# A change to a kernel

A Trainium2 kernel in Tile. Each change is traced through the code before it is run; then its result is given, and at the end why.

## The inputs

From the reference program:

~~~python
D_MODEL = 1024
BATCH = 1
SEQ = 512
DEPTH = 2
D_MIX = 2 * D_MODEL
GROUP_W = D_MIX // 4
CHUNK = 128
Q_BLOCK = 128
ROPE_THETA = 10000.0
EPS = 1e-6
NEG_INF = -1e30
RET_HEADS = 4
RET_DK = 64
RET_DV = GROUP_W // RET_HEADS
DIFF_HEADS = 4
DIFF_DK = 64
DIFF_DV = GROUP_W // DIFF_HEADS
SSD_HEAD_DIM = 64
SSD_HEADS = GROUP_W // SSD_HEAD_DIM
SSD_GROUPS = 2
SSD_STATE = 128
SSD_CONV = 4
SSD_XBC = GROUP_W + 2 * SSD_GROUPS * SSD_STATE
MLSTM_HEADS = 4
MLSTM_DH = GROUP_W // MLSTM_HEADS
MLSTM_CONV = 4
RET_COLS = 2 * RET_HEADS * RET_DK + 2 * GROUP_W
DIFF_COLS = 4 * GROUP_W
SSD_COLS = SSD_XBC + SSD_HEADS + GROUP_W
MLSTM_COLS = 2 * GROUP_W + GROUP_W + GROUP_W + 2 * MLSTM_HEADS + GROUP_W
IN_COLS = RET_COLS + DIFF_COLS + SSD_COLS + MLSTM_COLS
kernel_name = 'hymba_style_retention_diffattn_ssd_mlstm'
_first_inputs = setup_inputs
_narrow_inputs = setup_inputs
~~~

The reference program's inputs, by name, type and shape:

~~~text
x: float32 [1, 512, 1024]
norm_w: float32 [2, 1024]
w_in: float32 [2, 1024, 7696]
w_out: float32 [2, 2048, 1024]
diff_lambda: float32 [2, 4, 64]
diff_norm_w: float32 [2, 128]
ssd_conv_w: float32 [2, 4, 1024]
ssd_conv_b: float32 [2, 1024]
ssd_dt_bias: float32 [2, 8]
ssd_a_log: float32 [2, 8]
ssd_d: float32 [2, 8]
ssd_norm_w: float32 [2, 512]
mlstm_conv_w: float32 [2, 4, 1024]
mlstm_conv_b: float32 [2, 1024]
mlstm_gate_b: float32 [2, 8]
mlstm_norm_w: float32 [2, 512]
final_norm_w: float32 [1024]
~~~

## The kernel

This version passes the check below. Parts that the changes do not touch are left out, as marked.

~~~python
import math
import heapq
from contextlib import ExitStack
import numpy as np
import concourse.bass as bass
import concourse.tile as tile
from concourse import bass_utils, mybir
from concourse._compat import with_exitstack
F32 = mybir.dt.float32
F32R = mybir.dt.float32r
BF16 = mybir.dt.bfloat16
AF = mybir.ActivationFunctionType
ALU = mybir.AluOpType
AX = mybir.AxisListType
P = 128
S = 512
D = 1024
NT = S // P
KD = D // P
DEPTH = 2
GW = 512
EPS = 1e-6
NEG = -1e30
RQ, RV, RZ = 0, 512, 1024
DQ, DK, DV, DZ = 1536, 2048, 2560, 3072
XS, BC, DT, SZ = 3584, 4096, 4608, 4616
MQ, MK, MV, MO, MG, MZ = 5128, 5640, 6152, 6664, 7176, 7184
BLOCKS = [("mv", MV), ("mo", MO), ("mq", MQ), ("mk", MK), ("mz", MZ),
          ("dq", DQ), ("dk", DK), ("dv", DV), ("dz", DZ),
          ("xs", XS), ("bc", BC), ("sz", SZ),
          ("rqk", RQ), ("rv", RV), ("rz", RZ)]
BIDX = {n: i for i, (n, _) in enumerate(BLOCKS)}
GROUPS = {"r": 0, "d": 1, "s": 2, "m": 3}
R_DNW, R_SNW, R_MNW, R_GB, R_AL, R_SD, R_LAM = 0, 128, 640, 1152, 1168, 1176, 1184
R_W = 1184
ORDER = ["mv", "gates", "mq", "mk", "mlstm", "mo", "mz", "dk", "dq", "diff", "dv", "dz", "m", "xs", "bc", "ssd", "d",
         "rqk", "sz", "rv", "rz", "ret", "s", "r"]
QS = 4
W = {'norm': 9.0, 'g1': 1.5, 'g2': 7.3, 'g3': 1.8, 'g4': 10.4, 'mB': 1.8, 'mC': 1.3, 'mN': 5.0, 'mF': 9.6, 'sB': 10.2,
     'sN': 0.0, 'sF': 6.1, 'rC': 2.3, 'rN': 0.0, 'rF': 9.8, 'dT': 9.14, 'dN': 1.0, 'dM': 3.0, 'dV': 6.68, 'dF': 15.46,
     'm0': 5.3, 's0': 8.8, 'dT1': 0.6, 'dN1': 1.0, 'hp': 100, 'he': 100, 'hr': 50, 'hd': 50, 'dS': 4.7, 'dQ': 6.0,
     'ha': 50}
C_ID, C_TRI, C_TRIL, C_DEC, C_QW, C_KW, C_CC, C_SS, C_SG, C_CD = (
    0, 128, 256, 384, 896, 1152, 1156, 1668, 2180, 2196)
C_W = 2198
def _consts():
    c = np.zeros((P, C_W), np.float32)
    i = np.arange(P)
    c[:, C_ID:C_ID + P] = np.eye(P)
    c[:, C_TRI:C_TRI + P] = i[:, None] <= i[None, :]
    c[:, C_TRIL:C_TRIL + P] = np.where(i[:, None] >= i[None, :], 0.0, NEG)
    log_g = np.log(1.0 - np.exp2(-5.0 - np.arange(4)))
    rel = i[None, :] - i[:, None]
# ... lines 54 to 64 left out
    c[:, C_CC:C_CC + S] = np.tile(cos.T, (4, 1))
    c[:, C_SS:C_SS + S] = np.tile(np.concatenate([-sin.T, sin.T], 0), (2, 1))
# ... lines 67 to 69 left out
class Trunk:
    def __init__(self, ctx, tc, aps, dbg=None):
# ... lines 72 to 74 left out
        mk = lambda n, b, **k: ctx.enter_context(tc.tile_pool(name=n, bufs=b, **k))
        self.cp = mk("cp", 1)
        self.pool = mk("pool", 1)
        self.ps = mk("ps", 1, space=bass.MemoryType.PSUM)
        self.banks = [(0.0, b) for b in range(8)]
        self.bank = {}
        self.n = 0
        self.clk = 0.0
        self.heap = []
        self.done = set()
    def mm(self, out, lhsT, rhs, start=True, stop=True, share=1.0, **kw):
        n = 1
        for d in rhs.shape[1:]:
            n *= d
        self.clk += max(n, 64 if lhsT.dtype == F32 else 256) / 2400.0 * (4 if lhsT.dtype == F32 else 1) * share
        self.nc.tensor.matmul(out, lhsT=lhsT, rhs=rhs, start=start, stop=stop, **kw)
    def tr(self, out, src, ident=None):
        self.clk += 0.107
        self.nc.tensor.transpose(out, src, self.ident if ident is None else ident)
    def later(self, delay, fn):
        self.n += 1
        heapq.heappush(self.heap, (self.clk + delay, self.n, fn))
    def spawn(self, gen, delay=0.0):
        def step():
            for w in gen:
                self.later(w, step)
                return
        self.later(delay, step)
    def due(self):
        while self.heap and self.heap[0][0] <= self.clk:
            heapq.heappop(self.heap)[2]()
    def drive(self, filler):
        for w in filler:
            self.due()
            if w == "wait":
                assert self.heap
                t, _, fn = heapq.heappop(self.heap)
                self.clk = max(self.clk, t)
                fn()
        while self.heap:
            t, _, fn = heapq.heappop(self.heap)
            self.clk = max(self.clk, t)
            fn()
    def wait(self, key):
        while key not in self.done:
            yield "wait"
    def t(self, tag, shape, dt=F32, bufs=None):
        self.n += 1
        return self.pool.tile(shape, dt, tag=tag, name=f"{tag}_{self.n}", bufs=bufs)
    def pg(self):
        return self.t("w", [P, 512], bufs=7)
    def ev(self):
        return self.t("e", [P, 512], bufs=4)
    def sm(self, shape, dt=F32, tag=None, bufs=8):
        w = int(np.prod(shape[1:]))
        tag = tag or ("s4" if w <= 8 else "s64")
        return self.t(tag, shape, dt, bufs=bufs)
    def psum(self, tag="S"):
        self.n += 1
        _, b = heapq.heappop(self.banks)
        p = self.ps.tile([P, 512], F32, tag=f"b{b}", name=f"ps{tag}_{self.n}", bufs=1)
        self.bank[id(p)] = p, b
        return p
    def free(self, *ps):
        for p in ps:
            q, b = self.bank.pop(id(p))
            assert q is p
            heapq.heappush(self.banks, (self.clk, b))
    def setup(self):
        nc = self.nc
        self.h = [self.cp.tile([P, D], F32, name=f"h{t}") for t in range(NT)]
        for half in range(2):
            hs = slice(half * 512, (half + 1) * 512)
            nc.sync.dma_start(out=self.h[0][:, hs], in_=self.x[0:P, hs])
        self.load_nw(0, nc.sync)
        cst = self.cp.tile([P, C_W], F32, name="cst")
        nc.sync.dma_start(out=cst[:, 0:P], in_=self.cst[:, 0:P])
        self.rest = lambda: nc.sync.dma_start(out=cst[:, P:], in_=self.cst[:, P:])
        self.c = lambda o, w, p=P: cst[:p, o:o + w]
        self.ident = self.c(C_ID, P)
        self.ones = self.cp.tile([P, P], F32, name="ones")
        nc.vector.memset(self.ones, 1.0)
        p = self.psum()
        for _ in range(12):
            self.mm(p[:, 0:P], lhsT=self.ones, rhs=self.ones)
        self.free(p)
        self.nhalf = self.cp.tile([P, 8], F32, name="nhalf")
        nc.vector.memset(self.nhalf, -0.5)
        self.zrow = self.cp.tile([4, P], F32, name="zrow")
        nc.vector.memset(self.zrow, 0.0)
    def setup2(self):
        nc = self.nc
        self.cap = self.cp.tile([P, P], F32, name="cap")
        nc.vector.tensor_scalar(self.cap, self.c(C_TRI, P), 1.0, -NEG, ALU.subtract, ALU.mult)
        self.mlow = self.c(C_TRIL, P)
    def rsqrt(self, out, m, n):
        self.nc.gpsimd.tensor_tensor(out=out, in0=m, in1=self.nhalf[:, :n], op=ALU.pow)
    def bc(self, ap, n):
        return ap.unsqueeze(2).to_broadcast([ap.shape[0], ap.shape[1], n])
    def norm_stats(self, t, cuts=(0, 512, D)):
# ... lines 175 to 178 left out
        for i in range(n):
# ... lines 180 to 184 left out
            if i < n - 1:
                nc.vector.tensor_scalar(m, ms[:, i:i + 1], e, None, ALU.add)
                e = m
            else:
                nc.vector.tensor_scalar(m, ms[:, i:i + 1], e, 1.0 / D, ALU.add, ALU.mult)
        r = self.sm([P, 1])
        self.rsqrt(r, m, 1)
        return r
    def load_nw(self, l, eng):
        self.nw = [self.t("bcm", [P, 512], bufs=2) for _ in range(2)]
        for half in range(2):
            eng.dma_start(out=self.nw[half],
                          in_=self.nrm[l:l + 1, half * 512:(half + 1) * 512].to_broadcast([P, 512]))
    def params(self, l):
        nc = self.nc
        self.l = l
        if l:
            self.load_nw(l, nc.scalar)
        self.loads(l)
        self.spawn(self.params2(l), 12.0)
    def loads(self, l):
        nc = self.nc
        rows = self.t("rows", [P, R_W], bufs=1)
        nc.sync.dma_start(out=rows, in_=self.rows[l:l + 1, 0:R_W].to_broadcast([P, R_W]))
        lam = self.t("w", [P, 256], bufs=7)
        nc.sync.dma_start(out=lam, in_=self.rows[l:l + 1, R_LAM:R_LAM + 256].to_broadcast([P, 256]))
        cv = self.t("cv", [P, 2, 8, 5], bufs=2)
        nc.sync.dma_start(out=cv, in_=self.convp[l])
        self.prm = rows, lam, cv
# ... lines 214 to 236 left out
    def norm_in(self):
        self.uh = self.t("uh", [P, KD, S], F32R, bufs=1)
        self.ul = self.t("ul", [P, KD, S], F32R, bufs=1)
# ... lines 240 to 264 left out
    def split_half(self, raw, j, vector=False):
        nc = self.nc
        hi = self.t("whi", [P, 512], F32R, bufs=10)
        lo = self.t("wlo", [P, 512], F32R, bufs=10)
        with self.tc.high_priority(W["hp"]):
            (nc.vector.tensor_copy if vector else nc.scalar.copy)(out=hi, in_=raw)
            eng = nc.vector if j else nc.gpsimd
            eng.tensor_tensor(out=lo, in0=raw, in1=hi.bitcast(F32), op=ALU.subtract)
        return hi, lo
    def split_w(self, src, g):
        raw = self.t("raw", [P, 2, 512], bufs=2)
        self.nc.sync.dma_start(out=raw, in_=src)
        return [self.split_half(raw[:, j, :], 1) for j in range(2)]
    def load_block(self, name):
        b = BIDX[name]
        return [q for g in range(4) for q in self.split_w(self.win[self.l, b, :, 2 * g:2 * g + 2, :], g)]
    def start(self, evac):
        nc = self.nc
        E = mybir.EngineType
        b = BIDX["mv"]
        w = []
        def run(g, n=None):
            for i, _ in enumerate(g):
                if n and i == n - 1:
                    return
        with self.tc.manual_schedule(engines={E.Activation, E.DVE, E.Pool, E.SP}):
# ... lines 291 to 311 left out
            first = [(int(x[1]), ("hl".index(x[0]),)) for x in hl.split()]
            pr = [self.proj_tok("mv", evac, w, (t,), None if t else first) for t in range(NT)]
            run(n[0], 3)
            split(0, 1)
# ... lines 316 to 341 left out
    def steps_of(self, tiles, staggered):
        h = KD // 2 if staggered else KD
        for i, t in enumerate(tiles):
            if not i:
                yield from ((t, k) for k in range(h))
            for k in range(h, KD):
                yield t, k
                if i + 1 < len(tiles):
                    yield tiles[i + 1], k - h
            if not staggered and i + 1 < len(tiles):
                yield from ((tiles[i + 1], k) for k in range(KD))
    def proj_tok(self, name, evac, w=None, toks=range(NT), order=None):
        w = w or self.load_block(name)
        steps = [(t, k, parts) for t in toks for k, parts in order] if order else \
                [(t, k, (0, 1)) for t, k in self.steps_of(list(toks), name != "mv")]
        banks, n = {}, {}
        for t, k, parts in steps:
            if t not in banks:
                yield from self.wait(("u", self.l, t))
                banks[t] = self.psum("pj")
                n[t] = 0
            p = banks[t]
            ts_ = slice(t * P, (t + 1) * P)
            for part in parts:
                for u in (self.uh,) if part else (self.uh, self.ul):
                    n[t] += 1
                    self.mm(p, lhsT=u[:, k, ts_], rhs=w[k][part], start=(n[t] == 1), stop=(n[t] == 3 * KD))
            yield
            if n[t] == 3 * KD:
                evac(t, p)
                self.free(p)
                self.done.add((name, self.l, t))
    def proj_feat(self, name, evac):
        w = self.load_block(name)
        banks = {}
        for f, k in self.steps_of(range(4), True):
            p = banks[f] if k else banks.setdefault(f, self.psum("pj"))
            fs = slice(f * P, (f + 1) * P)
            hi, lo = w[k][0][:, fs], w[k][1][:, fs]
            self.mm(p, lhsT=hi, rhs=self.uh[:, k, :], start=(k == 0), stop=False)
            self.mm(p, lhsT=hi, rhs=self.ul[:, k, :], start=False, stop=False)
            self.mm(p, lhsT=lo, rhs=self.uh[:, k, :], start=False, stop=(k == KD - 1))
            yield
            if k == KD - 1:
                evac(f, p)
                self.free(p)
    def ev_silu(self, dst, tag, bufs, nwt=None):
        nc = self.nc
        def f(t, p):
            th = self.ev()
            nc.scalar.activation(th, p, AF.Tanh, scale=0.5)
            z = self.t(tag, [P, 512], bufs=bufs)
            nc.vector.scalar_tensor_tensor(z, th, 1.0, p, ALU.add, ALU.mult)
            if nwt is not None:
                nwt(z)
            dst.append(z)
        return f
    def ev_tanh(self, dst):
        def f(t, p):
            z = self.t("z", [P, 512], bufs=8)
            self.nc.scalar.activation(z, p, AF.Tanh, scale=0.5)
            dst.append(z)
        return f
    def ev_v(self, dst):
        def f(t, p):
            v = self.t("v", [P, 4, 129], bufs=4)
            vf = v.rearrange("p a b -> p (a b)")[:, 0:512]
            self.nc.scalar.copy(out=vf, in_=p)
            dst.append(vf)
        return f
    def ev_vaug(self, dst):
        def f(t, p):
            v = self.t("v", [P, 4, 129], bufs=4)
            self.nc.gpsimd.memset(v[:, :, 128:129], 1.0)
            self.nc.scalar.copy(out=v[:, :, 0:128], in_=p.rearrange("p (a b) -> p a b", a=4))
            dst.append(v)
        return f
    def ev_conv(self, dst, which, f0, last=None):
        nc = self.nc
        def f(j, p):
            w = self.cvh[:, which, f0 + j, :]
            acc = self.ev()
            with self.tc.high_priority(W["he"]):
                if j == last:
                    x = self.ev()
                    nc.scalar.copy(out=x, in_=p)
                    p = x
                nc.scalar.activation(acc, p, AF.Identity, scale=w[:, 3:4], bias=w[:, 4:5])
                for s in (1, 2, 3):
                    nc.vector.scalar_tensor_tensor(acc[:, s:], p[:, 0:S - s], w[:, 3 - s:4 - s], acc[:, s:],
                                                   ALU.mult, ALU.add)
            th = self.ev()
            nc.scalar.activation(th, acc, AF.Tanh)
            o = self.t("ft", [P, 512], bufs=11)
            nc.vector.scalar_tensor_tensor(o, th, 1.0, acc, ALU.add, ALU.mult)
            dst.append(o)
        return f
    def ev_rope(self, sink, scale=1.0):
        nc = self.nc
        def f(j, p):
            x = self.ev()
            with self.tc.high_priority(W["hr"]):
                for q in range(4):
                    o = q ^ 1
                    nc.scalar.activation(x[q * 32:q * 32 + 32, :], p[o * 32:o * 32 + 32, :], AF.Copy, scale=scale)
                r = self.t("ft", [P, 512], bufs=11)
                nc.vector.scalar_tensor_tensor(r, p, scale, self.c(C_CC, S), ALU.mult, ALU.mult)
            nc.gpsimd.tensor_tensor(out=x, in0=x, in1=self.c(C_SS, S), op=ALU.mult)
            nc.vector.tensor_tensor(out=r, in0=r, in1=x, op=ALU.add)
            sink(j, r)
        return f
    def tr4(self, srcs):
        p = self.psum()
        for j, s in enumerate(srcs):
            self.tr(p[:, j * P:(j + 1) * P], s)
        return p
    def finish_mix(self, mix):
        nc = self.nc
        p = self.tr4([mix[:, j * P:(j + 1) * P] for j in range(4)])
        mh = self.t("mh", [P, 512], F32R, bufs=4)
        ml = self.t("ml", [P, 512], F32R, bufs=4)
        nc.scalar.copy(out=mh, in_=p)
        nc.vector.tensor_tensor(out=ml, in0=p, in1=mh.bitcast(F32), op=ALU.subtract)
        self.free(p)
        return mh, ml
    def out_proj(self, g, mixt, tok_outer=False, after=None, cut=False, heads=False):
        nc = self.nc
        gi = GROUPS[g]
        w = [[x for q in range(2) for x in self.split_w(self.wout[self.l, gi, half, :, 2 * q:2 * q + 2, :], 2 * half + q)]
             for half in range(2)]
        l = self.l
        order = [(t, hf) for t in range(NT) for hf in range(2)] if tok_outer else \
                [(t, hf) for hf in range(2) for t in range(NT)]
        for t, hf in order:
            if hf == 0 or not tok_outer:
                yield from self.wait((g, l, t))
            m = lambda t, k: [x[:, t * P:(t + 1) * P] for x in mixt[k]] if heads else \
                [x[:, k * P:(k + 1) * P] for x in mixt[t]]
            cuts = self.cuts if cut and t == NT - 1 else (0, 512, D)
            for c0, c1 in zip(cuts, cuts[1:]):
                if c0 // 512 != hf:
                    continue
                bank = self.psum("pj")
                p = bank[:, 0:c1 - c0]
                cs = slice(c0 - hf * 512, c1 - hf * 512)
                for k in range(4):
                    hi, lo = w[hf][k]
                    mh, ml = m(t, k)
                    self.mm(p, lhsT=mh, rhs=hi[:, cs], start=(k == 0), stop=False)
                    self.mm(p, lhsT=ml, rhs=hi[:, cs], start=False, stop=False)
                    self.mm(p, lhsT=mh, rhs=lo[:, cs], start=False, stop=(k == 3))
                    yield
                hs = self.h[t][:, c0:c1]
                nc.vector.tensor_tensor(out=hs, in0=p, in1=hs, op=ALU.add)
                self.free(bank)
            if tok_outer and hf == 1:
                self.spawn(after(t))
    def gates_w(self):
        nc = self.nc
        raw = self.t("graw", [P, KD, 16], bufs=1)
        nc.scalar.dma_start(out=raw, in_=self.wg[self.l])
        wg = self.t("gw", [P, KD, 32], F32R, bufs=1)
        nc.scalar.copy(out=wg[:, :, 0:16], in_=raw)
        nc.vector.tensor_tensor(out=wg[:, :, 16:32], in0=raw, in1=wg[:, :, 0:16].bitcast(F32), op=ALU.subtract)
        self.wg_ = wg
    def gates(self):
        nc = self.nc
        if self.l:
# ... lines 510 to 517 left out
        nc.scalar.copy(out=gf, in_=p[0:32, :])
        self.free(p)
        yield W["g1"]
        pt = self.psum()
        for t in range(NT):
# ... lines 523 to 526 left out
        nc.vector.tensor_tensor(out=x, in0=pt[:, 0:64].rearrange("p (t j) -> p t j", t=NT),
                                in1=self.rw(R_GB, 16).unsqueeze(1).to_broadcast([P, NT, 16]), op=ALU.add)
        self.free(pt)
        ax = s()
        nc.vector.scalar_tensor_tensor(ax, x, -1.0, x, ALU.mult, ALU.max)
# ... lines 532 to 549 left out
        nc.vector.tensor_tensor(out=a[:, :, 0:8], in0=dt, in1=self.aneg.unsqueeze(1).to_broadcast([P, NT, 8]),
                                op=ALU.mult)
        yield W["g2"]
        pc = self.psum()
        af = a.rearrange("p t j -> p (t j)")
# ... lines 555 to 607 left out
        nc.sync.dma_start(out=self.gdr, in_=grow)
        yield W["g4"]
        pm = self.psum()
        for t in range(NT):
            self.tr(pm[:, t * 96:(t + 1) * 96], mr[:, t * P:(t + 1) * P], self.ident[0:96, 0:96])
        mt = self.t("mt", [P, NT, 96], bufs=1)
        nc.vector.tensor_copy(out=mt, in_=pm[:, 0:384].rearrange("p (t j) -> p t j", t=NT))
        self.free(pm)
        g16 = lambda: self.t("g16", [P, NT, 4], bufs=6)
        self.al, self.mu = al, mt[:, :, 32:36]
# ... lines 618 to 628 left out
        nc.scalar.activation(q3, q3, AF.Exp)
        self.done.add(("gates", self.l))
    def emit(self, l, t, g, mix, dst):
        if g in self.dbg:
            self.nc.sync.dma_start(out=self.dbg[g][l, t * P:(t + 1) * P, :], in_=mix)
        dst.append(self.finish_mix(mix))
        self.done.add((g, l, t))
    def bcast(self, src, n, t, tag, bufs):
        b = self.t(tag, [P, n, P], bufs=bufs)
        self.nc.sync.dma_start(out=b, in_=src[:, t * P:(t + 1) * P].unsqueeze(0).to_broadcast([P, n, P]))
        return b
    def pause(self, key):
        while key not in self.done:
            yield 0.4
    def mlstm(self, v, th, zs, q, k, res):
# ... lines 644 to 646 left out
        st = None
        yield from self.pause(("gates", l))
        for t in range(NT):
            ts_ = slice(t * P, (t + 1) * P)
            gb = self.bcast(self.gdr, 4, t, "bcm", 2)
            if t:
# ... lines 653 to 655 left out
                for h in range(4):
                    nc.gpsimd.tensor_tensor(out=qw[:, h * P:(h + 1) * P], in0=qw[:, h * P:(h + 1) * P],
                                            in1=q[h][:, ts_], op=ALU.mult)
            w = self.pg()
            for h in range(4):
                nc.vector.scalar_tensor_tensor(w[:, h * P:(h + 1) * P], gb[:, h, :], self.al[:, t, h:h + 1], self.cap,
                                               ALU.add, ALU.min)
            nc.scalar.activation(w, w, AF.Exp)
            s = self.psum("S")
            for h in range(4):
                self.mm(s[:, h * P:(h + 1) * P], lhsT=k[h][:, ts_], rhs=q[h][:, ts_])
            pt = self.pg()
            nc.vector.scalar_tensor_tensor(pt, s, sc, w, ALU.mult, ALU.mult)
            self.free(s)
            if t < NT - 1:
                kt = self.tr4([k[h][:, ts_] for h in range(4)])
                kw = self.pg()
                nc.vector.scalar_tensor_tensor(kw.rearrange("p (h d) -> p h d", h=4),
                                               kt.rearrange("p (h d) -> p h d", h=4), sc,
                                               self.bc(self.ws[:, t, :], P), ALU.mult, ALU.mult)
                self.free(kt)
            yield W["mB"]
            yield from self.pause(("mo", l, t))
            num = [self.psum("acc"), self.psum("acc")]
            for h in range(4):
                o = num[h // 2][:, (h % 2) * 129:(h % 2) * 129 + 129]
                self.mm(o, lhsT=pt[:, h * P:(h + 1) * P], rhs=v[t][:, h, :], start=True, stop=(t == 0))
                if t:
                    self.mm(o, lhsT=qw[:, h * P:(h + 1) * P], rhs=st[:, h, :], start=False, stop=True)
            if t < NT - 1:
                yield W["mC"]
                cu = [self.psum("S"), self.psum("S")]
                ns = self.t("state", [P, 4, 129], bufs=2)
                co = [cu[h // 2][:, (h % 2) * 129:(h % 2) * 129 + 129] for h in range(4)]
                for h in range(4):
                    self.mm(co[h], lhsT=kw[:, h * P:(h + 1) * P], rhs=v[t][:, h, :])
                for h in range(4):
                    if t == 0:
                        nc.scalar.copy(out=ns[:, h, :], in_=co[h])
                    else:
                        nc.vector.scalar_tensor_tensor(ns[:, h, :], st[:, h, :], self.cdm[:, t, h:h + 1], co[h],
                                                       ALU.mult, ALU.add)
                self.free(*cu)
                st = ns
            nv = [n[:, 0:258].rearrange("p (h e) -> p h e", h=2) for n in num]
            den = self.sm([P, 4])
            for j in range(2):
                nc.scalar.activation(den[:, 2 * j:2 * j + 2], nv[j][:, :, 128], AF.Abs)
            g = self.pg()
            for j in range(2):
                nc.vector.scalar_tensor_tensor(g[:, j * 256:(j + 1) * 256].rearrange("p (h e) -> p h e", h=2),
                                               th[t][:, j * 256:(j + 1) * 256].rearrange("p (h e) -> p h e", h=2),
                                               1.0, nv[j][:, :, 0:128], ALU.add, ALU.mult)
            self.free(*num)
            r = self.sm([P, 4])
            nc.vector.tensor_tensor(out=r, in0=den, in1=self.em[:, t, :], op=ALU.max)
            nc.vector.reciprocal(out=r, in_=r)
            bs = self.sm([P, 4, 6], tag="bs", bufs=2)
            mv = self.sm([P, 4, 2])
            for h in range(4):
                nc.vector.bn_stats(out=bs[:, h, :], in_=g[:, h * P:(h + 1) * P])
            for h in range(4):
                nc.vector.bn_aggr(out=mv[:, h, :], in_=bs[:, h, :])
            f = self.sm([P, 4])
            nc.vector.scalar_tensor_tensor(f, r, 0.25, r, ALU.mult, ALU.mult)
            nc.vector.tensor_tensor(out=f, in0=f, in1=mv[:, :, 1], op=ALU.mult)
# ... lines 722 to 724 left out
            nc.vector.scalar_tensor_tensor(f2, f2, 0.25, r, ALU.mult, ALU.mult)
            for h in range(4):
                hs = slice(h * P, (h + 1) * P)
                nc.vector.tensor_scalar(g[:, hs], g[:, hs], mv[:, h, 0:1], f2[:, h:h + 1], ALU.subtract, ALU.mult)
            self.spawn(self.fin_m(t, g, zs, res, l))
            yield W["mN"]
    def fin_m(self, t, g, zs, res, l):
        yield from self.pause(("mz", l, t))
        mix = self.pg()
        self.nc.gpsimd.tensor_tensor(out=mix, in0=g, in1=zs[t], op=ALU.mult)
        yield W["mF"]
        self.emit(l, t, "m", mix, res)
    def fin(self, l, t, g, mix, res, zs, key, w):
        yield from self.pause((key, l, t))
        self.nc.gpsimd.tensor_tensor(out=mix, in0=mix, in1=zs[t], op=ALU.mult)
        yield w
        self.emit(l, t, g, mix, res)
    def ssd(self, xs, bm, cm, zs, res):
        nc = self.nc
        l = self.l
        st = None
        b8 = lambda ap: self.bc(ap, 64)
        v8 = lambda ap: ap.rearrange("p (h d) -> p h d", h=8)
        for t in range(NT):
            ts_ = slice(t * P, (t + 1) * P)
            ab = [self.bcast(self.adr[g * 4:g * 4 + 4, :], 4, t, "bcm", 2) for g in range(2)]
            px = self.tr4([xs[j][:, ts_] for j in range(4)])
            xt = self.pg()
            nc.scalar.copy(out=xt, in_=px)
            self.free(px)
            xdt = self.pg()
            nc.gpsimd.tensor_tensor(out=v8(xdt), in0=v8(xt), in1=b8(self.dt_[:, t, :]), op=ALU.mult)
            cb = self.psum("S")
            for g in range(2):
                self.mm(cb[:, g * P:(g + 1) * P], lhsT=bm[g][:, ts_], rhs=cm[g][:, ts_])
            es = []
            for g in range(2):
                e = self.pg()
                for j in range(4):
                    h = g * 4 + j
                    nc.vector.scalar_tensor_tensor(e[:, j * P:(j + 1) * P], ab[g][:, j, :], self.ncs[:, t, h:h + 1],
                                                   self.cap, ALU.add, ALU.min)
                nc.scalar.activation(e, e, AF.Exp)
                ev = e.rearrange("p (h l) -> p h l", h=4)
                nc.vector.tensor_tensor(out=ev, in0=ev,
                                        in1=cb[:, g * P:(g + 1) * P].unsqueeze(1).to_broadcast([P, 4, P]),
                                        op=ALU.mult)
                es.append(e)
            self.free(cb)
            if t < NT - 1:
                pb = self.tr4([bm[g][:, ts_] for g in range(2)])
                bt = self.t("bt", [P, 256], bufs=2)
                nc.scalar.copy(out=bt, in_=pb[:, 0:256])
                self.free(pb)
                xds = self.pg()
                nc.gpsimd.tensor_tensor(out=v8(xds), in0=v8(xdt), in1=b8(self.ds[:, t, :]), op=ALU.mult)
            yd = self.pg()
            nc.gpsimd.tensor_tensor(out=v8(yd), in0=v8(xt), in1=b8(self.rw(R_SD, 8)), op=ALU.mult)
            yield W["sB"]
            y = self.psum("acc")
            for h in range(8):
                self.mm(y[:, h * 64:(h + 1) * 64], lhsT=es[h // 4][:, (h % 4) * P:(h % 4 + 1) * P],
                        rhs=xdt[:, h * 64:(h + 1) * 64])
            if t:
# ... lines 789 to 792 left out
                nc.vector.tensor_tensor(out=v8(y2), in0=v8(yo), in1=b8(self.ea[:, t, :]), op=ALU.mult)
                self.free(yo)
                nc.gpsimd.tensor_tensor(out=yd, in0=yd, in1=y2, op=ALU.add)
            if t < NT - 1:
                cu = self.psum("S")
# ... lines 798 to 802 left out
                if t == 0:
                    nc.scalar.copy(out=ns, in_=cu)
                else:
                    nc.gpsimd.tensor_tensor(out=v8(ns), in0=v8(st), in1=b8(self.cd[:, t, :]), op=ALU.mult)
                    nc.vector.tensor_tensor(out=ns, in0=cu, in1=ns, op=ALU.add)
                self.free(cu)
                st = ns
            nc.vector.tensor_tensor(out=yd, in0=y, in1=yd, op=ALU.add)
            self.free(y)
            self.spawn(self.fin_s(t, yd, zs, res, l))
            yield W["sN"]
    def fin_s(self, t, yd, zs, res, l):
        nc = self.nc
        yield from self.pause(("sz", l, t))
        nc.vector.tensor_tensor(out=yd, in0=yd, in1=zs[t], op=ALU.mult)
        ms = self.sm([P, 1])
        junk = self.t("e", [P, 512], BF16, bufs=4)
# ... lines 820 to 823 left out
        self.rsqrt(f, m, 1)
        mix = self.pg()
        nc.vector.tensor_scalar(f, f, 0.5, None, ALU.mult)
        nc.vector.scalar_tensor_tensor(mix, yd, f, self.rw(R_SNW, 512), ALU.mult, ALU.mult)
        yield W["sF"]
        self.emit(l, t, "s", mix, res)
    def retention(self, qk, v, zs, res):
        nc = self.nc
        l = self.l
        st = None
        v4 = lambda ap: ap.rearrange("p (h d) -> p h d", h=4)
        hr = lambda h: slice((h % 2) * 64, (h % 2) * 64 + 64)
        hc = lambda h: slice((h // 2) * P, (h // 2 + 1) * P)
        for t in range(NT):
            ts_ = slice(t * P, (t + 1) * P)
            if t:
                qw = self.t("cbs", [P, 256], bufs=1)
                for j in range(2):
                    nc.gpsimd.tensor_tensor(out=qw[:, j * P:(j + 1) * P], in0=qk[j][:, ts_],
                                            in1=self.c(C_QW + j * P, P), op=ALU.mult)
            s = [self.psum("S"), self.psum("S")]
            for h in range(4):
                self.mm(s[h % 2][:, hc(h)], lhsT=qk[2 + h // 2][hr(h), ts_], rhs=qk[h // 2][hr(h), ts_])
            sd = self.pg()
            for j in range(2):
                nc.vector.tensor_tensor(out=sd[:, j * 256:(j + 1) * 256], in0=s[j][:, 0:256],
                                        in1=self.c(C_DEC + j * 256, 256), op=ALU.mult)
            self.free(*s)
            if t < NT - 1:
                kw = self.t("bt", [P, 256], bufs=2)
                p = self.tr4([qk[2 + j][:, ts_] for j in range(2)])
                nc.vector.tensor_tensor(out=v4(kw), in0=v4(p[:, 0:256]), in1=self.bc(self.c(C_KW, 4), 64),
                                        op=ALU.mult)
                self.free(p)
            yield W["rC"]
            ob = [self.psum("acc"), self.psum("acc")]
            o = [ob[h % 2][:, hc(h)] for h in range(4)]
# ... lines 861 to 865 left out
            if t:
                for h in range(4):
                    self.mm(o[h], lhsT=qw[hr(h), (h // 2) * P:(h // 2 + 1) * P],
                            rhs=st[hr(h), (h // 2) * P:(h // 2 + 1) * P], start=False, stop=(h >= 2), share=0.5,
                            skip_group_check=True)
            if t < NT - 1:
                cu = self.psum("S")
                for h in range(4):
                    self.mm(cu[hr(h), (h // 2) * P:(h // 2 + 1) * P], lhsT=kw[:, h * 64:(h + 1) * 64],
                            rhs=v[t][:, h * P:(h + 1) * P])
                ns_ = self.t("state", [P, 4, 129], bufs=2)
                ns = ns_.rearrange("p a b -> p (a b)")[:, 0:256]
                if t == 0:
                    nc.scalar.copy(out=ns, in_=cu[:, 0:256])
                else:
                    for j in range(2):
                        js = slice(j * P, (j + 1) * P)
                        nc.vector.scalar_tensor_tensor(ns[:, js], st[:, js], self.c(C_CD + j, 1), cu[:, js],
                                                       ALU.mult, ALU.add)
                self.free(cu)
                st = ns
            ms = self.sm([P, 4])
            junk = self.t("e", [P, 512], BF16, bufs=4)
            for h in range(4):
                hs = slice(h * P, (h + 1) * P)
                nc.scalar.activation(junk[:, hs], o[h], AF.Square, accum_out=ms[:, h:h + 1])
            m = self.sm([P, 4])
            nc.vector.tensor_scalar(m, ms, 1.0 / P, EPS, ALU.mult, ALU.add)
            f = self.sm([P, 4])
            self.rsqrt(f, m, 4)
            nc.vector.tensor_scalar(f, f, 0.5, None, ALU.mult)
            mix = self.pg()
            for j in range(2):
                nc.vector.tensor_tensor(out=v4(mix)[:, j::2, :], in0=ob[j][:, 0:256].rearrange("p (h d) -> p h d", h=2),
                                        in1=self.bc(f[:, j::2], P), op=ALU.mult)
            self.free(*ob)
            self.spawn(self.fin(l, t, "r", mix, res, zs, "rz", W["rF"]))
            yield W["rN"]
    def split(self, x, tag, bufs):
        nc = self.nc
        hi, lo = [self.t(tag, [P, 512], dt, bufs=bufs).bitcast(F32R) for dt in [F32R if tag == "qs" else F32] * 2]
        nc.scalar.copy(out=hi, in_=x)
        nc.vector.tensor_tensor(out=lo, in0=x, in1=hi.bitcast(F32), op=ALU.subtract)
        return hi, lo
    def split_k(self, dst):
        return lambda h, x: dst.append(self.split(x, "ft", 11))
    def diff(self, q, k, v, zs, res):
        nc = self.nc
        l = self.l
        for h in range(4):
            yield from self.pause(("dq", l, h))
            qp = self.split(q[h], "qs", QS)
            yield W["dQ"]
            o = self.psum("acc")
            r = self.sm([P, NT, 2], tag="rsum")
            ca = self.sm([P, NT])
            for t in range(NT):
# ... lines 923 to 926 left out
                sj = [self.psum("S"), self.psum("S")]
                for i, (a, b) in enumerate(((0, 0), (0, 1), (1, 0))):
                    for j, s in enumerate(sj):
                        own = slice(j * 64, j * 64 + 64)
                        self.mm(s[:, 0:n], lhsT=qp[a][own, ts_], rhs=k[h][b][own, 0:n], start=(i == 0), stop=(i == 2),
                                share=0.5)
                with self.tc.high_priority(W["hd"]):
                    for j, s in enumerate(sj):
                        nc.vector.tensor_tensor(out=s[:, ts_], in0=s[:, ts_], in1=self.mlow, op=ALU.add)
                        nc.vector.tensor_reduce(out=nm[:, j:j + 1], in_=s[:, 0:n], axis=AX.X, op=ALU.max, negate=True)
                        nc.scalar.activation(pe[j][:, 0:n], s[:, 0:n], AF.Exp, bias=nm[:, j:j + 1],
                                             accum_out=r[:, t, j:j + 1])
                        self.free(s)
                    rr = self.sm([P, 1])
                    nc.vector.reciprocal(out=rr, in_=r[:, t, 1:2])
                    nc.vector.scalar_tensor_tensor(ca[:, t:t + 1], rr, r[:, t, 0:1], self.nlam, ALU.mult, ALU.mult)
                    a = pe[0]
                    nc.vector.scalar_tensor_tensor(a[:, 0:n], pe[1][:, 0:n], ca[:, t:t + 1], pe[0][:, 0:n],
                                                   ALU.mult, ALU.add)
                self.spawn(self.diff_av(l, t, h, a, o, v), W["dT"] + t * W["dT1"])
                yield W["dN"] + t * W["dN1"]
            self.spawn(self.diff_fin(h, o, r, zs, res, l))
            yield W["dM"]
    def diff_av(self, l, t, h, a, o, v):
        nc = self.nc
        n = (t + 1) * P
        pa = self.tr4([a[:, j * P:(j + 1) * P] for j in range(t + 1)])
        at = self.pg()
        with self.tc.high_priority(W["ha"]):
            if t % 2:
                nc.scalar.copy(out=at[:, 0:n], in_=pa[:, 0:n])
            else:
                nc.vector.tensor_copy(out=at[:, 0:n], in_=pa[:, 0:n])
        self.free(pa)
        yield W["dV"]
        yield from self.pause(("dv", l, t))
        hs = slice(h * P, (h + 1) * P)
        for j in range(t + 1):
            self.mm(o[:, t * P:n], lhsT=at[:, j * P:(j + 1) * P], rhs=v[j][:, hs], start=(j == 0), stop=(j == t))
        self.done.add(("av", l, t, h))
    def diff_fin(self, h, o, r, zs, res, l):
        nc = self.nc
        for t in range(NT):
            yield from self.pause(("av", l, t, h))
        hs = slice(h * P, (h + 1) * P)
        ms = self.sm([P, NT])
# ... lines 973 to 976 left out
        ri = self.sm([P, NT])
        nc.vector.reciprocal(out=ri, in_=r[:, :, 0])
        m = self.sm([P, NT])
        nc.vector.scalar_tensor_tensor(m, ri, 1.0 / P, ri, ALU.mult, ALU.mult)
        nc.vector.tensor_tensor(out=m, in0=m, in1=ms, op=ALU.mult)
        nc.vector.tensor_scalar(m, m, EPS, None, ALU.add)
        f = self.sm([P, NT])
        self.rsqrt(f, m, NT)
        nc.vector.tensor_tensor(out=f, in0=f, in1=ri, op=ALU.mult)
        mix = self.pg()
        nc.vector.tensor_tensor(out=mix.rearrange("p (t d) -> p t d", t=NT), in0=o.rearrange("p (t d) -> p t d", t=NT),
                                in1=self.bc(f, P), op=ALU.mult)
        self.free(o)
        for t in range(NT):
            yield from self.pause(("dz", l, t))
            ts_ = slice(t * P, (t + 1) * P)
            nc.gpsimd.tensor_tensor(out=mix[:, ts_], in0=mix[:, ts_], in1=zs[t][:, hs], op=ALU.mult)
        yield W["dF"]
        res.append(self.finish_mix(mix))
        if h == 3:
            for t in range(NT):
                self.done.add(("d", l, t))
    def filler(self, depth):
        for l in range(depth):
            if l == 0:
                self.l = 0
                self.norm_in()
            steps = self.layer(l, l == depth - 1)
            for name in ORDER:
                yield from steps[name]()
    def layer(self, l, last):
        nc = self.nc
        mv, th, mq, mk, mz, rm = [], [], [], [], [], []
        dv, dz, dq, dk, rd = [], [], [], [], []
        xs, bc, sz, rs = [], [], [], []
        qk, rv, rz, rr = [], [], [], []
        first = [True]
        def begin():
            if l:
                yield from self.proj_tok("mv", self.ev_vaug(mv))
            else:
                yield from self.start(self.ev_vaug(mv))
                self.spawn(self.params2(0))
        def mixer(gen, delay=0.0):
            def f():
                self.spawn(gen(), delay)
                return ()
            return f
        def times_mnw(z):
            nc.gpsimd.tensor_tensor(out=z, in0=z, in1=self.rw(R_MNW, 512), op=ALU.mult)
        def times_dnw(z):
            z = z.rearrange("p (h d) -> p h d", h=4)
            nc.gpsimd.tensor_tensor(out=z, in0=z, in1=self.dnw.unsqueeze(1).to_broadcast([P, 4, P]), op=ALU.mult)
        def got_q(h, x):
            dq.append(x)
            self.done.add(("dq", l, h))
        def after(t):
            if last:
                return self.final_t(t)
            if first[0]:
                first[0] = False
                self.params(l + 1)
                self.norm_in()
            return self.norm_in_t(t)
        def end():
            if last:
                self.load_nw(DEPTH, nc.scalar)
            yield from self.out_proj("r", rr, True, after, last)
        tok = lambda name, evac: lambda: self.proj_tok(name, evac)
        feat = lambda name, evac: lambda: self.proj_feat(name, evac)
# ... lines 1047 to 1097 left out
def trunk_kernel(ctx: ExitStack, tc, aps, dbg=None, depth=DEPTH):
    k = Trunk(ctx, tc, aps, dbg)
    with tc.manual_schedule(engines={mybir.EngineType.PE}):
        k.drive(k.filler(depth))
# ... lines 1102 to 1117 left out
_OUTS = [((1, S, D), "float32")]
def kernel(**inputs):
# ... lines 1120 to 1123 left out
    for name, a in _layout({k: np.asarray(v) for k, v in inputs.items()}).items():
        arrays[f"in_{name}_dram"] = a
        args.append(nc.dram_tensor(f"in_{name}_dram", a.shape, mybir.dt.from_np(a.dtype), kind="ExternalInput").ap())
    for i, (shape, dtype) in enumerate(_OUTS):
        args.append(nc.dram_tensor(f"out_{i}_dram", shape, mybir.dt.from_np(np.dtype(dtype)),
# ... lines 1129 to 1134 left out
~~~

## The check

Each version is built for the chip and then run in the instruction-level simulator with its race detector on. The run must end, and the outputs must be finite and agree with the reference within bounds. A version can fail by a data race, a semaphore race, a deadlock, NaN or inf, wrong values, a read of memory that it has not written, or a refusal by the build. The simulator fills memory that was never written with NaN and refuses most reads of bytes that still belong to an earlier tile. Tile gives a tile its slot at its first write; tiles of one tag take their slots in the order in which the code first writes them, while other ready work may be reordered; a deadlock over slots is found when the kernel is built. The race detector takes semaphore waits and drains, with what follows from them, as order. Queue order serves between TensorE's matmuls and transposes, except in the row-tile case below; on another engine it does not order a compute instruction's write after an earlier compute instruction's read, whatever the distance. It also counts as data races, when nothing orders them, two engines on one PSUM bank and 32-partition quadrant, reads included; two matmuls from different row tiles of one tiling mode into one bank and quadrant; and two Pool instructions in which different Q7 cores both read or both write the same 16 partitions, the cores being counted from each operand's start partition. A wait on an engine's compute instruction covers its earlier compute instructions. Most reads of SBUF or PSUM bytes last written under another tensor's name are refused, padding included.

## Change 1, to the kernel above

~~~diff
--- before.py
+++ after.py
@@ -34,11 +34,11 @@
 R_DNW, R_SNW, R_MNW, R_GB, R_AL, R_SD, R_LAM = 0, 128, 640, 1152, 1168, 1176, 1184
 R_W = 1184
 ORDER = ["mv", "gates", "mq", "mk", "mlstm", "mo", "mz", "dk", "dq", "diff", "dv", "dz", "m", "xs", "bc", "ssd", "d",
-         "rqk", "sz", "rv", "rz", "ret", "s", "r"]
+         "rqk", "sz", "rv", "ret", "rz", "s", "r"]
 QS = 4
-W = {'norm': 9.0, 'g1': 1.5, 'g2': 7.3, 'g3': 1.8, 'g4': 10.4, 'mB': 1.8, 'mC': 1.3, 'mN': 5.0, 'mF': 9.6, 'sB': 10.2,
-     'sN': 0.0, 'sF': 6.1, 'rC': 2.3, 'rN': 0.0, 'rF': 9.8, 'dT': 9.14, 'dN': 1.0, 'dM': 3.0, 'dV': 6.68, 'dF': 15.46,
-     'm0': 5.3, 's0': 8.8, 'dT1': 0.6, 'dN1': 1.0, 'hp': 100, 'he': 100, 'hr': 50, 'hd': 50, 'dS': 4.7, 'dQ': 6.0,
+W = {'norm': 9.0, 'g1': 1.5, 'g2': 7.3, 'g3': 1.8, 'g4': 12.4, 'mB': 1.8, 'mB3': 3.0, 'mC': 1.3, 'mN': 5.0, 'mF': 9.6, 'sB': 10.2,
+     'sN': 0.0, 'sF': 7.3, 'rC': 2.3, 'rN': 3.0, 'rF': 6.0, 'dT': 9.14, 'dN': 1.0, 'dM': 3.0, 'dV': 6.68, 'dF': 14.0,
+     'm0': 6.4, 's0': 8.8, 'dT1': 0.6, 'dN1': 1.0, 'hp': 100, 'he': 100, 'hr': 50, 'hd': 50, 'dS': 4.7, 'dQ': 6.0,
      'ha': 50}
 C_ID, C_TRI, C_TRIL, C_DEC, C_QW, C_KW, C_CC, C_SS, C_SG, C_CD = (
     0, 128, 256, 384, 896, 1152, 1156, 1668, 2180, 2196)
@@ -135,11 +135,11 @@
         p = self.ps.tile([P, 512], F32, tag=f"b{b}", name=f"ps{tag}_{self.n}", bufs=1)
         self.bank[id(p)] = p, b
         return p
-    def free(self, *ps):
+    def free(self, *ps, lag=1.0):
         for p in ps:
             q, b = self.bank.pop(id(p))
             assert q is p
-            heapq.heappush(self.banks, (self.clk, b))
+            heapq.heappush(self.banks, (self.clk + lag, b))
     def setup(self):
         nc = self.nc
         self.h = [self.cp.tile([P, D], F32, name=f"h{t}") for t in range(NT)]
@@ -369,7 +369,7 @@
             yield
             if n[t] == 3 * KD:
                 evac(t, p)
-                self.free(p)
+                self.free(p, lag=1.5)
                 self.done.add((name, self.l, t))
     def proj_feat(self, name, evac):
         w = self.load_block(name)
@@ -384,7 +384,7 @@
             yield
             if k == KD - 1:
                 evac(f, p)
-                self.free(p)
+                self.free(p, lag=3.0)
     def ev_silu(self, dst, tag, bufs, nwt=None):
         nc = self.nc
         def f(t, p):
@@ -462,7 +462,7 @@
         ml = self.t("ml", [P, 512], F32R, bufs=4)
         nc.scalar.copy(out=mh, in_=p)
         nc.vector.tensor_tensor(out=ml, in0=p, in1=mh.bitcast(F32), op=ALU.subtract)
-        self.free(p)
+        self.free(p, lag=1.5)
         return mh, ml
     def out_proj(self, g, mixt, tok_outer=False, after=None, cut=False, heads=False):
         nc = self.nc
@@ -666,7 +666,7 @@
                 self.mm(s[:, h * P:(h + 1) * P], lhsT=k[h][:, ts_], rhs=q[h][:, ts_])
             pt = self.pg()
             nc.vector.scalar_tensor_tensor(pt, s, sc, w, ALU.mult, ALU.mult)
-            self.free(s)
+            self.free(s, lag=2.0)
             if t < NT - 1:
                 kt = self.tr4([k[h][:, ts_] for h in range(4)])
                 kw = self.pg()
@@ -674,7 +674,7 @@
                                                kt.rearrange("p (h d) -> p h d", h=4), sc,
                                                self.bc(self.ws[:, t, :], P), ALU.mult, ALU.mult)
                 self.free(kt)
-            yield W["mB"]
+            yield W["mB" if t < NT - 1 else "mB3"]
             yield from self.pause(("mo", l, t))
             num = [self.psum("acc"), self.psum("acc")]
             for h in range(4):
@@ -706,7 +706,7 @@
                 nc.vector.scalar_tensor_tensor(g[:, j * 256:(j + 1) * 256].rearrange("p (h e) -> p h e", h=2),
                                                th[t][:, j * 256:(j + 1) * 256].rearrange("p (h e) -> p h e", h=2),
                                                1.0, nv[j][:, :, 0:128], ALU.add, ALU.mult)
-            self.free(*num)
+            self.free(*num, lag=2.0)
             r = self.sm([P, 4])
             nc.vector.tensor_tensor(out=r, in0=den, in1=self.em[:, t, :], op=ALU.max)
             nc.vector.reciprocal(out=r, in_=r)
@@ -770,7 +770,7 @@
                                         in1=cb[:, g * P:(g + 1) * P].unsqueeze(1).to_broadcast([P, 4, P]),
                                         op=ALU.mult)
                 es.append(e)
-            self.free(cb)
+            self.free(cb, lag=3.0)
             if t < NT - 1:
                 pb = self.tr4([bm[g][:, ts_] for g in range(2)])
                 bt = self.t("bt", [P, 256], bufs=2)
@@ -936,7 +936,7 @@
                         nc.vector.tensor_reduce(out=nm[:, j:j + 1], in_=s[:, 0:n], axis=AX.X, op=ALU.max, negate=True)
                         nc.scalar.activation(pe[j][:, 0:n], s[:, 0:n], AF.Exp, bias=nm[:, j:j + 1],
                                              accum_out=r[:, t, j:j + 1])
-                        self.free(s)
+                        self.free(s, lag=2.5)
                     rr = self.sm([P, 1])
                     nc.vector.reciprocal(out=rr, in_=r[:, t, 1:2])
                     nc.vector.scalar_tensor_tensor(ca[:, t:t + 1], rr, r[:, t, 0:1], self.nlam, ALU.mult, ALU.mult)
@@ -986,7 +986,7 @@
         mix = self.pg()
         nc.vector.tensor_tensor(out=mix.rearrange("p (t d) -> p t d", t=NT), in0=o.rearrange("p (t d) -> p t d", t=NT),
                                 in1=self.bc(f, P), op=ALU.mult)
-        self.free(o)
+        self.free(o, lag=6.0)
         for t in range(NT):
             yield from self.pause(("dz", l, t))
             ts_ = slice(t * P, (t + 1) * P)
~~~

### Trace

**Step 1. The hunks.**
- `ORDER`: `"ret"` and `"rz"` swap, so `retention` is spawned before the `rz` projection. This touches trace order, tags `w`, `bt`, `cbs`, `state`, `e`, `s4`, `z`, `raw`, `whi`, `wlo`, `mh`, `ml` and PSUM banks.
- `W`: `g4` 10.4→12.4, new `mB3` 3.0, `sF` 6.1→7.3, `rN` 0→3.0, `rF` 9.8→6.0, `dF` 15.46→14.0, `m0` 5.3→6.4.
- `free`: gains `lag=1.0`; the heap key becomes `self.clk + lag`.
- `proj_tok`, `proj_feat`, `finish_mix`: lags 1.5, 3.0, 1.5.
- `mlstm`: lags 2.0 on `s` and `num`; the yield at t=3 uses `mB3`.
- `ssd`: lag 3.0 on `cb`. `diff`: 2.5 on `s`. `diff_fin`: 6.0 on `o`.

No engine instruction, operand or shape is added or removed.

**Step 2. Can a lag hand out a bank that is still in use?**
`psum()` does `_, b = heapq.heappop(self.banks)` and discards the key. The lag only picks which free bank comes out. Each call makes a new tile with `tag=f"b{b}"`, `bufs=1`, so its first write waits for the release of the previous tile in that bank. Every `free` stands after the last traced reader: `s` after `pt`, `num` after `den` and `g`, `cb` after both `ev` products, `o` after `mix`. Bank reuse remains ordered.

**Step 3. Can stale written-bits in a different bank matter?**
The Trainium skill, "PSUM — Partial Sum Buffer", states that a first matmul clears the bits of the whole bank over the quadrants written. `mm` defaults to `start=True`. `proj_*`, `out_proj`, `diff` and `diff_av` open each group with a start, and the `mlstm` pair per head closes before the next head starts. The first `retention` matmuls into `ob` (lines 861 to 865) are left out. Every printed group begins by clearing, whichever bank it got.

**Step 4. Is `mB3` defined?**
`'mB3': 3.0` is in `W` and is used at t=3. The next line is still `pause(("mo", l, t))`, which guards `th[t]`.

**Step 5. Does `retention` read anything not yet traced?**
`qk` comes from `rqk` and `v` from `rv`; both precede `"ret"`, and `filler` exhausts each with `yield from`. `zs` is read only in `fin`, after `pause((key, l, t))` with key `"rz"`. That key is added after `evac(t, p)` has appended to the list, so `zs[t]` exists. `out_proj("r")` waits on `("r", l, t)`. The spawn delay of `ret` is in lines 1047 to 1097, left out.

**Step 6. The clock during `rz`.**
One `proj_tok` step is 3 matmuls × 512/2400 = 0.64. `steps_of` staggered over 4 tiles gives 32 steps: t0 k0–3 (steps 1–4), then t0 k4 at 5, k5 at 7, k6 at 9, k7 at 11; t1 ends at 19, t2 at 27, t3 at 32. From the start of `rz` the keys arrive at about 7.0, 12.2, 17.3 and 20.5, plus the clock that mixers add.

A `retention` trip adds about 0.85 (4 fp32 score matmuls at 128/2400×4), 0.2 (2 transposes), the 2.3 yield, about 2 (output and state matmuls) and the 3.0 yield. The filler's matmuls fill the yields. A trip is about 8 on the clock. `mix` is therefore written at about 5.5, 14, 22 and 30. The `rz` keys shift by retention's own matmul time, to at least about 10, 17, 23 and 26. `fin` for t=0 pauses about 4.5, for t=1 at least about 3, for t=2 at least a little and for t=3 little or nothing.

**Step 7. Can tag `w` (7 slots) deadlock?**
A cycle over this tag alone needs every slot held by tiles whose last access is traced after the allocation that needs a slot.
- `retention`: `sd` lives across the `rC` yield. `mix` lives through the pause plus `rF`=6.0 until `finish_mix`. `mix0` spans 5.5 to about 16, `mix1` 14 to at least 23, `mix2` 22 to at least 29, `mix3` 30 to at least 36. At most two `mix` and one `sd` are live: 3 slots.
- `fin_s`: each `yd` is held until `("sz", l, t)`, then `mix` for 7.3. The whole `rv` projection, 20.5 long, lies between `sz` and `ret`. The `ssd` mixer starts after `bc` and has `d` (8×4×0.64 = 20.5), `rqk`, `sz` and `rv` behind it, about 82 in all, against four trips of about 13 plus `s0` 8.8. Its tiles are released before `ret` begins.

Three of seven slots are taken at the peak. Before the change `rN` was 0 and `rF` 9.8, which stacked about as many `mix` tiles.

**Step 8. Does the bank heap run dry?**
An empty heap would raise at build. During `rz` the staggered projection holds 2 banks across yields. Inside one `retention` segment, `s` takes 2 and frees them, and `p` takes 1. After `rC`, `ob` takes 2 and `cu` 1, all freed before `yield W["rN"]` in the printed lines. `finish_mix` takes and frees 1 with no yield. The peak is 2 + 3 = 5 of 8.

**Step 9. The other tags now interleaved with `rz`.**
- `e` (4 slots): `th` in `ev_silu` and `junk` in `retention` each have all accessors traced with no yield between.
- `v` (4 slots): all four `rv` tiles are written before `ret`, as before.
- `mh`/`ml` (4 slots each): here lies the sharpest question. The four `s` pairs are held until `out_proj("s")`, which follows `rz`. The first `r` pair is written at about 10 + 6.0 = 16, before `rz` ends at 26 or later. Would an `r` pair need a slot still held by `s`, whose matmul readers are traced later? `finish_mix` writes `mh` on ScalarE from `p`. `out_proj("s")` needs `split_half` copies on ScalarE, and `hi` slots of `whi`.

**Step 10. Following that question.**
`trunk_kernel` fixes only the PE order: `manual_schedule(engines={PE})`. The `r0` transposes into `p` need only `mix`, so PE runs them. The copy into `mh` has no slot and stays pending; ScalarE's other ready work can be placed ahead. The bank of `p` stays occupied until that copy runs, yet `self.free(p, lag=1.5)` returns it to the heap at about 16.

The `s` slots release by token. `out_proj("s")` runs in order `(t, hf) for hf in range(2) for t`, so `mixt[0]` is last read at hf=1, t=0, the fifth group. That is at least about 26 + 5×2.56 = 39.

Between 16 and 39 the code pops a bank for `rz` tile 3, banks for retention t=2 and t=3 (6 each), further `tr4` calls and five `out_proj` groups: more than 15 pops from a heap of 8 ordered by key. The bank keyed 17.5 is popped by about 22. The matmul into that new tile waits for the release of `p`, which needs the `mh` copy. That copy needs an `s` slot, which needs `out_proj("s")` matmuls later in the fixed PE order. The chain is a cycle.

**Step 11. Why the passing version escapes, and what could close it.**
Before, `ret` started just ahead of `"s"`, and the first emit fell at about 5.5 + 9.8 = 15.3. `s` slot 0 released at about 12.8 plus retention's matmul time of several units, so the two were near each other; a short overlap only needs the bank to stay unpopped until group five. Now the gap is at least about 23. Only a large `ret` spawn delay, in the left-out lines, would narrow it. The printed default is `delay=0.0`, and the named delays in `W` are `m0`, `s0` and `dS`, with none for `ret`.

**Step 12. Forecast.**
Lags, `mB3` and list reads close on their lines. The `mh`/`ml` slot cycle through PSUM bank reuse and the fixed PE order follows from the printed code. The build is expected to report a deadlock over slots.

Verdict before the run: it deadlocks (chance of passing: 14 in 100).

### Result

The version deadlocked.

~~~text
DeadlockException: Deadlock detected!
Tile raw_1554_4649 (needed by I-4650, InstDMACopy from kernel.py::276) is waiting for a slot of tag 'raw' of pool 'pool' (bufs=2); all of that tag's slots are held by raw_1544_4629, raw_1549_4639.
Tile cbs_1521_4566 (needed by I-4567, InstTensorTensor from kernel.py::842) is waiting for a slot of tag 'cbs' of pool 'pool' (bufs=1); all of that tag's slots are held by cbs_1488_4471.
Tile v_1698_5206 (needed by I-5207, InstMemset from kernel.py::415) is waiting for a slot of tag 'v' of pool 'pool' (bufs=4); all of that tag's slots are held by v_1407_4248, v_1408_4265, v_1691_5136, v_1696_5178.
Tile mh_1485_4467 (needed by I-4469, InstTensorCopy from kernel.py::463) is waiting for a slot of tag 'mh' of pool 'pool' (bufs=4); all of that tag's slots are held by mh_1333_4024, mh_1363_4079, mh_1398_4169, mh_1402_4195.
Tile whi_1547_4635 (needed by I-4637, InstTensorCopy from kernel.py::270) is waiting for a slot of tag 'whi' of pool 'pool' (bufs=10); all of that tag's slots are held by whi_1413_4273, whi_1416_4279, whi_1418_4283, whi_1421_4289, whi_1423_4293, whi_1426_4299, whi_1428_4303, whi_1540_4621, whi_1542_4625, whi_1545_4631.
Tile psacc_1501_4507 (needed by I-4510, InstMatmult from kernel.py::90) is waiting for a slot of tag 'b5' of pool 'ps' (bufs=1); all of that tag's slots are held by psS_1484_4462.
If the tiles on a line above must be live at the same time, raise bufs= for their tag or give some of them another tag.
  line 1130, in kernel: with tile.TileContext(nc) as tc:
~~~

## Trying a fix

Step 10 found this cycle. In the message, `mh_1485` (I-4469) waits for the four `mh` slots, held by 1333, 1363, 1398 and 1402; its source bank `psS_1484` keeps tag `b5` from `psacc_1501` (I-4510), which stalls PE. A repair must trace each `r` transpose after the `s` matmuls that release its pair.

~~~diff
--- before.py
+++ after.py
@@ -495,4 +495,6 @@
                 nc.vector.tensor_tensor(out=hs, in0=p, in1=hs, op=ALU.add)
                 self.free(bank)
+            if hf == 1:
+                self.done.add(("read", g, l, t))
             if tok_outer and hf == 1:
                 self.spawn(after(t))
@@ -739,4 +741,6 @@
         self.nc.gpsimd.tensor_tensor(out=mix, in0=mix, in1=zs[t], op=ALU.mult)
         yield w
+        if g == "r":
+            yield from self.pause(("read", "s", l, t))
         self.emit(l, t, g, mix, res)
     def ssd(self, xs, bm, cm, zs, res):
@@ -993,4 +997,5 @@
             nc.gpsimd.tensor_tensor(out=mix[:, ts_], in0=mix[:, ts_], in1=zs[t][:, hs], op=ALU.mult)
         yield W["dF"]
+        yield from self.pause(("read", "m", l, h))
         res.append(self.finish_mix(mix))
         if h == 3:
~~~

Each `r` pair now follows the last printed readers of the `s` pair whose slot it takes, so PE never waits on itself; the `d` pairs are gated against `m` in the same way, since `dF` shrank. The cost is `w` slots: four `mix` tiles, or three and one `sd`, make four of seven. The `z` reads stay ahead of the gate. Bank choices shift, and a second cycle behind the first, perhaps over left-out lines, remains possible. Chance of passing: 77 in 100.

The patched version passed the check.

The run confirms that the patched version passes the check; it was not run on a chip. The patch cures the fault and keeps `"ret"` ahead of `"rz"`, but gives up tracing an `r` transpose before its token's `hf == 1` group. "A repair must trace" is too strong: enough further slots would also do, if SBUF had room for them. That `s` pairs hold the slots is likely, not printed. The gate on `"m"` guesses at a left-out call and no run tested it alone.

## Why change 1 failed

The deciding rule comes from the code and the message: when every slot of its tag is held, a tile's first write waits until a holder's accesses finish, and under this `manual_schedule` TensorE runs in trace order. The kernel before the change has the same `finish_mix` apart from the lag; there `ret` started directly before `"s"` with `rF` 9.8, which likely placed the emit late enough.

On a chip. The build stops while the instructions are being ordered, so no program exists and nothing reaches a chip.

The trace in hindsight. Step 10 decided it: the pending copy and the bank freed while occupied are what the message shows, the fixed PE order is in `trunk_kernel`, and the patched version, which gates the emit, passes.

Step 11 is right that `W` names no start delay for `ret`, but the step's list of delays is a guess from names, since the `mixer` calls are left out. Step 6 gave "about 0.85" for the score matmuls as plain arithmetic, which holds (4×128/2400×4); its "about 2" rests partly on left-out lines, and so do the times of steps 7, 9 and 10. The first result settles the spawn-delay doubt: no delay closed the gap. Step 10 is false in "(6 each)": in the printed lines t=2 pops 6 banks, but t=3 skips `p` and `cu` under `if t < NT - 1` and pops 4; the cycle does not depend on that count.

To carry over. When a change moves a producer earlier under a fixed TensorE order, count the slots of each tag it allocates and find where the current holders' last matmul readers are traced. If no slot is free and the waiting write evacuates a PSUM bank that a matmul ahead of those readers reuses, the slots deadlock.
